# A change to a kernel

A Trainium2 kernel in Tile for eight cores. Each change is traced through the code before it is run; then its result is given, and at the end why.

## The inputs

From the reference program:

~~~python
D_MODEL = 1024
BATCH = 1
SEQ = 512
DEPTH = 2
N_META = 16
BLOCK = 128
WINDOW = 128
ATT_HEADS = 8
ATT_KV_HEADS = 2
HEAD_DIM = 64
SSM_HEADS = 16
SSM_HEAD_DIM = 64
SSM_INNER = SSM_HEADS * SSM_HEAD_DIM
SSM_GROUPS = 2
SSM_STATE = 64
SSM_CONV = 4
CONF_DIM = D_MODEL
CONF_KERNEL = 31
D_FF = 4 * D_MODEL
EPS = 1e-6
LN_EPS = 1e-5
Q_W = ATT_HEADS * HEAD_DIM
KV_W = ATT_KV_HEADS * HEAD_DIM
BC_W = SSM_GROUPS * SSM_STATE
XBC_W = SSM_INNER + 2 * BC_W
S_Q = Q_W
S_K = S_Q + KV_W
S_V = S_K + KV_W
S_Z = S_V + SSM_INNER
S_XBC = S_Z + XBC_W
IN_W = S_XBC + SSM_HEADS
MIX_W = Q_W + SSM_INNER
N_EVEN = (DEPTH + 1) // 2
N_ODD = DEPTH // 2
FRONT_PAD = BLOCK - N_META
kernel_name = "hybrid_swa_ssd_conformer_trunk"
~~~

The reference program's inputs, by name, type and shape, before any split over the cores:

~~~text
x: bfloat16 [1, 512, 1024]
meta_tokens: bfloat16 [16, 1024]
mix_norm_even: bfloat16 [1, 1024]
w_in: bfloat16 [1, 1024, 3088]
ssm_conv_w: bfloat16 [1, 4, 1280]
ssm_conv_b: bfloat16 [1, 1280]
dt_bias: bfloat16 [1, 16]
a_log: bfloat16 [1, 16]
d_skip: bfloat16 [1, 16]
ssm_norm_w: bfloat16 [1, 1024]
q_norm: bfloat16 [1, 64]
k_norm: bfloat16 [1, 64]
sinks: bfloat16 [1, 8]
w_out: bfloat16 [1, 1536, 1024]
mix_norm_odd: bfloat16 [1, 1024]
pw1_w: bfloat16 [1, 1024, 2048]
pw1_b: bfloat16 [1, 2048]
dw_w: bfloat16 [1, 31, 1024]
dw_b: bfloat16 [1, 1024]
ln_g: bfloat16 [1, 1024]
ln_b: bfloat16 [1, 1024]
pw2_w: bfloat16 [1, 1024, 1024]
pw2_b: bfloat16 [1, 1024]
mlp_norm: bfloat16 [2, 1024]
w_up: bfloat16 [2, 1024, 4096]
w_down: bfloat16 [2, 4096, 1024]
~~~

## The kernel

This version passes the check below. Parts that the changes do not touch are left out, as marked.

~~~python
import numpy as np
import ml_dtypes
import concourse.bass as bass
from concourse import mybir
BF = mybir.dt.bfloat16
F32 = mybir.dt.float32
AF = mybir.ActivationFunctionType
OP = mybir.AluOpType
AX = mybir.AxisListType
EPS = 1e-6
LN_EPS = 1e-5
NEG = -1e30
# ... lines 13 to 33 left out
C_ID, C_TRI, C_SEL, C_DIST = 0, 128, 256, 512
# ... lines 35 to 66 left out
R_CWX, R_CWB, R_CBX, R_CBB, R_SN, R_QK, R_GO, R_GM = 0, 4, 8, 9, 10, 11, 12, 13
R_BA, R_BG, R_DWB, R_LNG, R_LNB, R_P2B, R_DW = 15, 16, 17, 18, 19, 20, 21
# ... lines 69 to 71 left out
def kernel(tc, ins, outs):
    nc = tc.nc
    out = outs[0]
    V, S, T, P, D = nc.vector, nc.scalar, nc.tensor, nc.gpsimd, nc.sync
# ... lines 76 to 84 left out
    with ExitStack() as es:
        W = es.enter_context(tc.sbuf_pool(name="wts", bufs=1))
        K = es.enter_context(tc.sbuf_pool(name="keep", bufs=1))
        X = es.enter_context(tc.sbuf_pool(name="tmp", bufs=2))
        RX = es.enter_context(tc.sbuf_pool(name="rx", bufs=3))
        PM = es.enter_context(tc.psum_pool(name="pm", bufs=3))
        PY = es.enter_context(tc.psum_pool(name="py", bufs=1))
        PA = es.enter_context(tc.psum_pool(name="pa", bufs=2))
        PS = es.enter_context(tc.psum_pool(name="ps", bufs=2))
        def dbg(name, ap, shape, dt):
            if DBG:
                t = nc.dram_tensor("dbg_" + name, list(shape), dt)
                nc.sync.dma_start(out=t[tuple(slice(None) for _ in shape)], in_=ap)
# ... lines 98 to 104 stand in the diff
        S.dma_start(out=xt[64:80, :], in_=ins["meta_tokens"][:, :])
        ct = W.tile([128, C_END], BF, name="ct")
        S.dma_start(out=ct[:, 0:256], in_=ctab[:, 0:256])
        gT = K.tile([128, 8], BF, name="gT")
        S.dma_start(out=gT[:], in_=ins["mix_norm_even"][0].rearrange("(k p) -> p k", p=128))
        dw_in = K.tile([31, 128], BF, name="dw_in")
        S.dma_start(out=dw_in[:], in_=ins["dw_w"][0])
        ident = ct[:, C_ID:C_ID + 128]
        tri = ct[:, C_TRI:C_TRI + 128]
# ... lines 114 to 120 left out
        sel2 = W.tile([16, 2, 128], F32, name="sel2")
# ... lines 122 to 127 left out
        S.add_instruction(mybir.InstLoadActFuncSet(act_func_set_id=6, name=nc.get_next_instruction_name(), engine=S.engine))
        def power(o, i, scale, p, bias=None):
# ... lines 130 to 133 left out
        def warm(n, behind=None, cols=512):
            wps = PA.tile([128, 512], F32, name="at", tag="at")
# ... lines 136 to 140 left out
        def beat(f):
            def g(*a, **k):
                m = f(*a, **k)
                beats.append(m)
                return m
            return g
# ... lines 147 to 151 left out
        win = W.tile([128, 8, 578], BF, name="win", tag="win")
# ... lines 153 to 157 left out
        def load_win(idx, gate=None):
            for o, src, w in [offs[i] for i in idx]:
                d = D.dma_start(out=win[:, :, o:o + w], in_=wi[:, :, bass.ds(src, w)])
                if gate is not None:
# ... lines 162 to 168 stand in the diff
        V.tensor_scalar(ssx[:, 2:3], ssx[:, 1:2], 1.0 / 1024, EPS, OP.mult, OP.add)
        power(ssx[:, 3:4], ssx[:, 0:1], 1.0 / 1024, -0.5, bias=ssx[:, 2:3])
        dgx = K.tile([80, 2, 80], BF, name="dgx")
        V.tensor_scalar(dgx[:, 0, :], ident[0:80, 0:80], ssx[:, 3:4], None, OP.mult)
        V.scalar_tensor_tensor(dgx[:, 1, :], ident[0:80, 0:80], ssx[:, 3:4], dgx[:, 0, :], OP.mult, OP.subtract)
# ... lines 174 to 178 left out
        uT = [K.tile([128, 8, 272], BF, name="uTA", tag="partA"), K.tile([128, 8, 256], BF, name="uTB", tag="partB")]
# ... lines 180 to 182 left out
        for i in range(2):
            for j in range(2):
                v_up = V.tensor_tensor(fl[i][:, 4 * j:4 * j + 4, :], up[j][:, :, 32 * i:32 * i + 32], gain_k(j, 32), OP.mult)
        for j in range(2):
            V.tensor_tensor(uT[0][:, 4 * j:4 * j + 4, 0:16], up[j][:, :, 64:80], gain_k(j, 16), OP.mult)
        turn = []
# ... lines 189 to 256 left out
        wup = [W.tile([128, 8, 512], BF, name="wup0"), None]
# ... lines 258 to 261 left out
        def load_mlp(L, i):
            for j in range(4):
                L.append(D.dma_start(out=wup[i][:, 2 * j:2 * j + 2, :], in_=ins["w_up"][i, j * 256:j * 256 + 256, :].rearrange("(k p) f -> p k f", p=128)))
            for j in range(4):
                L.append(D.dma_start(out=wdn[i][:, j:j + 1, :], in_=ins["w_down"][i, j * 128:j * 128 + 128, :].rearrange("(m p) f -> p m f", p=128)))
        def late_loads():
# ... lines 268 to 286 left out
        def paced(L, depth, gate=None):
            for i, d in enumerate(L):
                if i >= depth:
                    after(d, L[i - depth], sync=True)
                elif gate is not None:
                    after(d, gate, sync=True)
# ... lines 293 to 299 left out
        pc = K.tile([128, 24], F32, name="pc")
        after(V.tensor_copy(pc[:, 0:15], pp[:, 0:15]), v_up)
        def col(r):
            return pc[:, r:r + 1]
        V.tensor_scalar(pc[0:64, R_QK:R_QK + 1], pc[0:64, R_QK:R_QK + 1], 0.125, None, OP.mult)
        cdx = K.tile([128, 9, 128], BF, name="cdx")
        for i in (4, 5, 6, 7, 0, 1, 2, 3):
            cdx_last = V.tensor_scalar(cdx[:, i, :], ident, col(R_CWX + i), None, OP.mult)
        after(V.tensor_copy(spf[:, 4:5], sp[:, 4:5]), v_up)
# ... lines 309 to 314 stand in the diff
                V.tensor_copy(bias[:, o + 16:o + 17], sp[:, 4:5])
            sk = K.tile([32, 1], F32, name="sk")
            V.tensor_tensor(sk[:], spf[0:32, 4:5], ident[0:32, 16:17], OP.mult)
            V.tensor_scalar(bias[0:32, D_TM:D_TM + 272], bias[0:32, D_TM:D_TM + 272], sk[:], None, OP.add)
        pc2 = K.tile([128, 6], F32, name="pc2")
        dwd = K.tile([128, 31, 128], BF, name="dwd")
        gl = K.tile([128, 30 + 528], BF, name="gl")
        V.memset(gl[:, 0:30], 0.0)
        def conv_taps():
            pw = PS.tile([128, 64], BF, name="pp", tag="sd")
# ... lines 325 to 333 left out
        xraw = K.tile([128, 3 + 528], BF, name="xraw")
        braw = K.tile([128, 3 + 528], BF, name="braw")
# ... lines 336 to 344 left out
        def residual():
            hp = PM.tile([128, 528], BF, name="hp", tag="mm")
            T.transpose(hp[:, 0:16], xm[:], ident[0:16, 0:16])
            for b in range(4):
                T.transpose(hp[:, 16 + b * 128:144 + b * 128], xr[:, b, :], ident)
            for h in H:
                h.h = X.tile([128, h.nt], F32, name=f"h0{h.s}", tag="hx" + h.s)
                S.copy(h.h[:], hp[:, h.t0:h.t0 + h.nt])
        def sigmoid_of(e, o):
            S.activation(o, e, AF.Exp, scale=-1.0)
# ... lines 355 to 367 stand in the diff
            nt, u = h.nt, uT[h.i]
            ps = PM.tile([128, 272], F32, name="mm", tag="mm")
            for k in range(8):
                m = T.matmul(ps[:, 0:nt], lhsT=win[:, k, o:o + 128], rhs=u[:, k, :], start=k == 0, stop=k == 7)
            return ps[:, 0:nt]
        def stage_qk(h):
            nt, u, s = h.nt, uT[h.i], h.s
            nb = len(h.blk)
# ... lines 376 to 385 stand in the diff
            if h.i == 0:
                V.tensor_copy(kM[:, 0:16], kT[:, 0:16])
                h.kT_op = kT_op
        def stage_vdt(h):
            nt, u, s = h.nt, uT[h.i], h.s
            nb = len(h.blk)
            h.dt = K.tile([128, 3, 2], F32, name="dt" + s)
            h.ahl = K.tile([128, 3, 4], BF, name="ahl" + s)
            if h.i == 0:
                V.memset(h.dt[:, 0, :], 0.0)
            pvt = PM.tile([128, 512], F32, name="mm", tag="mm")
            pv = pvt[:, 0:66 * nb].rearrange("p (b f) -> p b f", b=nb)
            for c, (o, L) in enumerate(h.blk):
                for k in range(8):
                    T.matmul(pv[0:L, c, :], lhsT=u[:, k, o:o + L], rhs=win[:, k, 512:578], start=k == 0, stop=k == 7)
            if h.i == 0:
                S.copy(vt[0:16, 0, 0:64], pv[0:16, 0, 0:64])
# ... lines 403 to 413 stand in the diff
            V.tensor_copy(h.ahl[:, 0:nb, 0:2], ad)
            h.dt_op = V.tensor_tensor(h.ahl[:, 0:nb, 2:4], ad, h.ahl[:, 0:nb, 0:2], OP.subtract)
        def stage_bc(h):
# ... lines 417 to 448 stand in the diff
            nm = K.tile([128, 3], BF, name="nm" + s)
            for c, (o, L) in enumerate(h.blk):
                b = h.b0 + c
                q = h.qT[:, o:o + L]
                kc = kT[:, h.t0 + o:h.t0 + o + L]
# ... lines 454 to 460 left out
                sc = PA.tile([128, 512], F32, name="at", tag="at")
                T.matmul(sc[0:L, 0:n], lhsT=ident[0:L, 0:L], rhs=bias[0:L, bo:bo + n], start=True, stop=True)
                f = 0
                for kk, m in pieces:
# ... lines 465 to 470 stand in the diff
            else:
                T.matmul(sm[0:17, 0:nt].rearrange("p (c f) -> p c f", c=2), lhsT=ident[0:17, 0:17],
                         rhs=bias[0:17, D_TM + 144:D_TM + 272].unsqueeze(1).to_broadcast([17, 2, 128]), start=True, stop=True)
            T.matmul(sm[0:17, 0:nt], lhsT=kM[:], rhs=h.qT[:, 0:nt], start=False, stop=True, skip_group_check=True)
# ... lines 475 to 481 left out
            sT = PA.tile([128, 512], F32, name="at", tag="at")
            if h.i == 0:
                T.matmul(sT[:, 0:384], lhsT=ident, rhs=bias[:, D_TC - 128:D_TC + 256], start=True, stop=True)
            else:
                T.matmul(sT[:, 0:512].rearrange("p (c f) -> p c f", c=2), lhsT=ident,
                         rhs=bias[:, D_TC:D_TC + 256].unsqueeze(1).to_broadcast([128, 2, 256]), start=True, stop=True)
            for i, (c, o, p) in enumerate(slots):
# ... lines 489 to 494 stand in the diff
                beat(T.matmul)(sm[0:17, o:o + L], lhsT=nm[0:L, c:c + 1].to_broadcast([L, 17]), rhs=ident[0:L, 0:L],
                         start=False, stop=True, skip_group_check=True)
                if npc:
                    T.matmul(sT[:, f:f + 128 * npc].rearrange("p (c f) -> p c f", c=npc), lhsT=nm[:, c:c + 1].to_broadcast([128, 128]),
                             rhs=ident.unsqueeze(1).to_broadcast([128, npc, 128]), start=False, stop=True, skip_group_check=True)
                    f += 128 * npc
            pT = X.tile([128, 512], BF, name="pT", tag="pT")
# ... lines 502 to 507 stand in the diff
                beat(T.matmul)(ov[:, o:o + 128], lhsT=vt[:, h.b0 + c - p, :], rhs=pT[:, i * 128:i * 128 + 128],
                         start=False, stop=True, skip_group_check=True)
# ... lines 510 to 515 stand in the diff
            ag(s, h.rxa[:], h.att[:, 0:nt])
            dbg("att" + s, h.att[:, 0:nt], [64, nt], BF)
            dbg("q" + s, h.qT[:, 0:nt], [64, nt], BF)
        def stage_decay(h):
# ... lines 520 to 549 stand in the diff
            T.matmul(y[:, 0:nt], lhsT=cdx[:, 8, :], rhs=h.xs[:, 0:nt], start=True, stop=True)
            groups = [[0], [1, 2]] if h.i == 0 else [[0, 1]]
            for g in groups:
                nc_ = len(g)
                L = h.blk[g[0]][1]
                o0 = h.blk[g[0]][0]
# ... lines 556 to 602 stand in the diff
                    if not (h.i == 1 and i == nc_ - 1):
# ... lines 604 to 609 stand in the diff
            S.mul(h.mx[:, 0:nt], yz[:, 0:nt], col(R_SN))
# ... lines 611 to 622 stand in the diff
                    after(m, behind)
                pay = K.tile([1, n], BF, name="py" + nm)
                S.copy(pay[:], ps[0:1, 0:n])
                return pay[:]
            rx = K.tile([8, n], BF, name="ry" + nm)
            return rx, make
        def row_power(rx, n, lhsT, scale, p, tag):
            ps = PA.tile([128, 512], F32, name="at", tag="at")
# ... lines 631 to 634 left out
        def send_h(h, pay, nm, behind=None):
            n = pay.shape[1]
            h.rx = RX.tile([128, 8, n], BF, name="rh" + nm, tag="rx" + h.s)
            h.rq, make = ssq_rows(h.h[:], n, nm, behind)
            ag(h.s, h.rx[:], pay[:], rows=(h.rq[:], make))
        def stage_wout(h):
            nt = h.nt
            pa = PM.tile([128, 272], F32, name="mm", tag="mm")[:, 0:nt]
# ... lines 643 to 649 stand in the diff
                for r in range(4):
                    T.matmul(ps[g], lhsT=wos[:, 4 * g + r, :], rhs=h.rxs[:, 4 * g + r, :], start=r == 0, stop=r == 3)
            h.wout = rb, ps
        def stage_fin(h, nm, gain, behind=None):
            nt = h.nt
            rb, ps = h.wout
            V.tensor_tensor(rb[0][:, 0:nt], rb[0][:, 0:nt], ps[0], OP.mult)
            V.tensor_tensor(h.h[:], h.h[:], rb[0][:, 0:nt], OP.add)
            hg = X.tile([128, 272], F32, name="hg", tag="hg")[:, 0:nt]
            V.tensor_scalar(hg, h.h[:], gain, None, OP.mult)
            V.tensor_tensor(rb[1][:, 0:nt], rb[1][:, 0:nt], ps[1], OP.mult)
            pay = K.tile([128, nt], BF, name="ph" + nm)
            V.scalar_tensor_tensor(pay[:], rb[1][:, 0:nt], gain, hg, OP.mult, OP.add)
            V.tensor_tensor(h.h[:], h.h[:], rb[1][:, 0:nt], OP.add)
            dbg("h1" + h.s, h.h[:], [128, h.nt], F32)
            send_h(h, pay, nm, behind)
# ... lines 666 to 674 stand in the diff
                for k in range(8):
                    mu = T.matmul(ps, lhsT=wup[layer][:, k, m * 128:(m + 1) * 128], rhs=h.rx[:, k, :], start=k == 0, stop=k == 7)
                    h.up_last = mu
                    if k == 0 and m == ms[0] and behind is not None:
                        after(mu, behind)
                rl = X.tile([128, 272], F32, name="rl", tag="rl")
                if m % 2 == 0:
                    S.activation(rl[:, 0:n], ps, AF.Relu)
                    S.activation(a[:, m, 0:n], rl[:, 0:n], AF.Square)
# ... lines 684 to 689 stand in the diff
            for d in range(8):
                ps = psum_mm(d)[:, 0:n]
                for m in range(4):
                    T.matmul(ps, lhsT=wdn[layer][:, m, d * 128:(d + 1) * 128], rhs=a[:, m, 0:n], start=m == 0, stop=m == 3)
                if d % 2 == 0:
# ... lines 695 to 700 stand in the diff
        def stage_res(h, n, nm, gain, nm2):
            red, rbs = h.red, h.rbs
            hg = X.tile([128, 272], F32, name="hg", tag="hg")[:, 0:n]
            S.mul(hg, h.h[:], gain)
            t = X.tile([128, 272], F32, name="t", tag="t")
            ps = psum_mm(0)[:, 0:n]
            for r in range(8):
                h.red_last = T.matmul(ps, lhsT=ident, rhs=red[:, r, :], start=r == 0, stop=r == 7)
            V.tensor_tensor(t[:, 0:n], ps, rbs[:, 0:n], OP.mult)
            pay = K.tile([128, n], BF, name="ph" + nm2)
            h.pay_op = V.scalar_tensor_tensor(pay[:], t[:, 0:n], gain, hg, OP.mult, OP.add)
            hn = X.tile([128, n], F32, name="hm" + nm, tag="hx" + h.s)
            V.tensor_tensor(hn[:], h.h[:], t[:, 0:n], OP.add)
            h.h = hn
            send_h(h, pay, nm2)
        B2 = [(0, 128), (128, 128)]
        def col2(r):
            return pc2[:, r - R_BA:r - R_BA + 1]
        def conf_params():
            pp2 = PS.tile([128, 64], BF, name="pp2", tag="sd")
            T.transpose(pp2[:, 0:6], prm2[:], ident[0:6, 0:6])
            V.tensor_copy(pc2[:, 0:6], pp2[:, 0:6])
# ... lines 723 to 753 stand in the diff
            pay = K.tile([2, 256], F32, name="pl" + h.s)
            rx = K.tile([16, 256], F32, name="rl" + h.s)
# ... lines 756 to 781 stand in the diff
            ag(h.s, h.rxc[:], sv[:], "R p f -> S p R f")
        def stage_conf2(h, nm, gain):
            o = 16 if h.i == 0 else 0
            h0 = h.h[:, o:o + 256]
            hg = X.tile([128, 272], F32, name="hg", tag="hg")[:, 0:256]
            V.tensor_scalar(hg, h0, col2(R_P2B), gain, OP.add, OP.mult)
            ps = PM.tile([128, 272], F32, name="mm", tag="mm")[:, 0:256]
# ... lines 789 to 796 left out
            send_h(h, pay, nm)
        def stage_turn(h):
            hl = K.tile([128, 2, 256], BF, name="hl" + h.s)
            V.tensor_copy(hl[:, 0, :], h.h[:])
            V.tensor_tensor(hl[:, 1, :], h.h[:], hl[:, 0, :], OP.subtract)
# ... lines 802 to 807 stand in the diff
                T.matmul(ps[:, 256 + b:257 + b], lhsT=h.rq[:, b * 128:b * 128 + 128], rhs=ones[0:8, 0:1], start=True, stop=True)
            V.tensor_copy(hT[:], ps[:, 0:256].rearrange("p (b d) -> p b d", b=2))
            power(rc[:], ps[:, 256:258], 1.0 / 1024, -1.0)
        def stage_last(h):
            h.last = []
            reds = RX.tile([128, 2, 8, 128], BF, name="rd" + h.s, tag="rx" + h.s)
            for b in range(2):
                part = K.tile([128, 8, 128], BF, name=f"pt{b}{h.s}", tag=f"pt{b}")
                for c in range(2):
                    ps = psum_mm(2 * b + c)
# ... lines 818 to 826 stand in the diff
                ps = PA.tile([128, 512], F32, name="at", tag="at")
                for r in range(8):
                    h.red_last = T.matmul(ps[:, 0:128], lhsT=ident, rhs=red[:, r, :], start=r == 0, stop=r == 7)
                fo = K.tile([128, 128], BF, name=f"fo{b}{h.s}")
                V.scalar_tensor_tensor(fo[:], ps[:, 0:128], rc[:, b:b + 1], hT[:, b, :], OP.mult, OP.add)
                ro = ros[:, b]
# ... lines 833 to 899 stand in the diff
~~~

## The check

Each version is built for the chip and then run in the instruction-level simulator with its race detector on. The run must end, and the outputs must be finite and agree with the reference within bounds. A version can fail by a data race, a semaphore race, a deadlock, NaN or inf, wrong values, a read of memory that it has not written, or a refusal by the build. The simulator fills memory that was never written with NaN and refuses most reads of bytes that still belong to an earlier tile. Tile gives a tile its slot at its first write; tiles of one tag take their slots in the order in which the code first writes them, while other ready work may be reordered; a deadlock over slots is found when the kernel is built.

## Change 1, to the kernel above

~~~diff
--- before.py
+++ after.py
@@ -98,7 +98,7 @@
         def after(later, earlier, sync=False):
             cls = mybir.DependencyClass.Sync if sync else mybir.DependencyClass.NoSync
             tc.add_manual_dep(later.ins, earlier.ins.name, mybir.DependencyInfo(cls, mybir.DependencyReason.DATA), reason="order")
-        xt = K.tile([80, 1024], BF, name="xt")
+        xt = K.tile([80, 1024], BF, name="xt", tag="EB")
         x2 = ins["x"][0]
         D.dma_start(out=xt[0:32, :], in_=x2[bass.ds(pid_s * 32, 32), :])
         x_load = D.dma_start(out=xt[32:64, :], in_=x2[bass.ds(pid_s * 32 + 256, 32), :])
@@ -162,7 +162,7 @@
                     after(d, gate, sync=True)
             return d
         load_win((4, 5, 6, 7))
-        junk = K.tile([80, 1024], BF, name="junk")
+        junk = K.tile([80, 1024], BF, name="junk", tag="EA")
         ssx = K.tile([80, 4], F32, name="ssx")
         S.activation(junk[:, 0:560], xt[:, 0:560], AF.Square, accum_out=ssx[:, 0:1])
         V.scalar_tensor_tensor(junk[:, 560:], xt[:, 560:], 1.0, xt[:, 560:], OP.mult, OP.mult, accum_out=ssx[:, 1:2])
@@ -309,6 +309,8 @@
         after(V.tensor_tensor(cdx[:, 8, :].rearrange("p (h d) -> p h d", h=2), ident.rearrange("p (h d) -> p h d", h=2),
                               sp[:, 5:7].unsqueeze(2).to_broadcast([128, 2, 64]), OP.mult), v_up)
         bias = K.tile([128, D_END], BF, name="bias")
+        neg = K.tile([128, 128], BF, name="neg")
+        after(V.tensor_scalar(neg[:], tri, 1.0, -NEG, OP.subtract, OP.mult), v_up)
         def make_bias(kT_op):
             after(V.tensor_scalar(bias[:], ct[:, C_DIST:C_END], tb[:, 0:1], None, OP.mult), kT_op)
             for o in (D_M1, D_M2, D_M0):
@@ -355,13 +357,18 @@
             S.activation(o, o, AF.Ln, bias=1.0)
             return S.activation(o, o, AF.Exp, scale=-1.0)
         def silu_from(ps, outs_, n, fbias, nm):
-            c = X.tile([128, 272], F32, name="c" + nm, tag="gg")[:, 0:n]
-            e = X.tile([128, 272], F32, name="e" + nm, tag="th")[:, 0:n]
+            c = X.tile([128, 272], F32, name="c" + nm, tag="sc", bufs=4)[:, 0:n]
+            e = X.tile([128, 272], F32, name="e" + nm, tag="se", bufs=4)[:, 0:n]
             if fbias is None:
                 V.tensor_scalar(c, ps, -43.0, None, OP.max)
             else:
                 V.tensor_scalar(c, ps, fbias, -43.0, OP.add, OP.max)
-            sigmoid_of(c, e)
+            yield
+            S.activation(e, c, AF.Exp, scale=-1.0)
+            yield
+            S.activation(e, e, AF.Ln, bias=1.0)
+            yield
+            S.activation(e, e, AF.Exp, scale=-1.0)
             for o, (p0, p1_) in outs_:
                 V.tensor_tensor(o, c[p0:p1_], e[p0:p1_], OP.mult)
         def proj(h, o):
@@ -376,10 +383,12 @@
             ps = proj(h, 384)
             sq = X.tile([128, 272], BF, name="sq", tag="sq")
             S.activation(sq[:, 0:nt], ps, AF.Square)
+            yield
             ms = PA.tile([128, 512], F32, name="at", tag="at")[:, 0:nt]
             beat(T.matmul)(ms, lhsT=blk64, rhs=sq[:, 0:nt], start=True, stop=True)
             rq = X.tile([128, 272], F32, name="rq", tag="rq")
             power(rq[:, 0:nt], ms, 1.0, -0.5)
+            yield
             h.qT = K.tile([64, 272], BF, name="qT" + s)
             V.scalar_tensor_tensor(h.qT[:, 0:nt], ps[0:64], pc[0:64, R_QK:R_QK + 1], rq[0:64, 0:nt], OP.mult, OP.mult)
             kT_op = V.scalar_tensor_tensor(kT[:, h.t0:h.t0 + nt], ps[64:128], pc[64:128, R_QK:R_QK + 1], rq[64:128, 0:nt], OP.mult, OP.mult)
@@ -403,11 +412,13 @@
                 V.tensor_tensor(h.dt[0:16, 0, :], pv[0:16, 0, 64:66], spf[0:16, 0:2], OP.add)
             S.copy(vt[:, h.b0 + nb - 2:h.b0 + nb, 0:64], pv[:, nb - 2:nb, 0:64])
             V.tensor_tensor(h.dt[:, nb - 2:nb, :], pv[:, nb - 2:nb, 64:66], spf[:, 0:2].unsqueeze(1).to_broadcast([128, 2, 2]), OP.add)
+            yield
             d = h.dt[:, 0:nb, :]
             e1 = X.tile([128, 3, 2], F32, name="e1", tag="e1")[:, 0:nb, :]
             S.activation(e1, d, AF.Abs)
             S.activation(e1, e1, AF.Exp, scale=-1.0)
             S.activation(e1, e1, AF.Ln, bias=1.0)
+            yield
             V.scalar_tensor_tensor(d, d, 0.0, e1, OP.max, OP.add)
             ad = X.tile([128, 3, 2], F32, name="ad", tag="ad")[:, 0:nb, :]
             V.tensor_tensor(ad, d, na[:].unsqueeze(1).to_broadcast([128, nb, 2]), OP.mult)
@@ -417,32 +428,30 @@
             nt, u, s = h.nt, uT[h.i], h.s
             nb = len(h.blk)
             ps = proj(h, 256)
-            h.gate = S.copy(braw[:, 3 + h.t0:3 + h.t0 + nt], ps)
+            S.copy(braw[:, 3 + h.t0:3 + h.t0 + nt], ps)
         def stage_x(h):
             nt, u, s = h.nt, uT[h.i], h.s
             nb = len(h.blk)
             ps = proj(h, 128)
-            V.tensor_copy(xraw[:, 3 + h.t0:3 + h.t0 + nt], ps)
-        def stage_sconv(h):
-            nt, u, s = h.nt, uT[h.i], h.s
-            nb = len(h.blk)
-            h.Bt = K.tile([64, 272], BF, name="Bt" + s)
-            h.Ct = K.tile([64, 272], BF, name="Ct" + s)
-            h.xs = K.tile([128, 272], BF, name="xs" + s)
+            S.copy(xraw[:, 3 + h.t0:3 + h.t0 + nt], ps)
+        def stage_sconv(h, part):
+            nt, s = h.nt, h.s
+            if part == "b":
+                h.Bt = K.tile([64, 272], BF, name="Bt" + s)
+                h.Ct = K.tile([64, 272], BF, name="Ct" + s)
+                outs_, c0, raw, b = [(h.Bt[:, 0:nt], (0, 64)), (h.Ct[:, 0:nt], (64, 128))], 4, braw, R_CBB
+            else:
+                h.xs = K.tile([128, 272], BF, name="xs" + s)
+                outs_, c0, raw, b = [(h.xs[:, 0:nt], (0, 128))], 0, xraw, R_CBX
             ps = PM.tile([128, 272], F32, name="mm", tag="mm")[:, 0:nt]
             for k in range(4):
-                beat(T.matmul)(ps, lhsT=cdx[:, 4 + k, :], rhs=braw[:, h.t0 + k:h.t0 + k + nt], start=k == 0, stop=k == 3)
-            silu_from(ps, [(h.Bt[:, 0:nt], (0, 64)), (h.Ct[:, 0:nt], (64, 128))], nt, col(R_CBB), "b")
-            ps = PM.tile([128, 272], F32, name="mm", tag="mm")[:, 0:nt]
-            for k in range(4):
-                beat(T.matmul)(ps, lhsT=cdx[:, k, :], rhs=xraw[:, h.t0 + k:h.t0 + k + nt], start=k == 0, stop=k == 3)
-            silu_from(ps, [(h.xs[:, 0:nt], (0, 128))], nt, col(R_CBX), "x")
+                T.matmul(ps, lhsT=cdx[:, c0 + k, :], rhs=raw[:, h.t0 + k:h.t0 + k + nt], start=k == 0, stop=k == 3)
+            yield from silu_from(ps, outs_, nt, col(b), part + s)
         def stage_z(h):
-            nt, u, s = h.nt, uT[h.i], h.s
-            nb = len(h.blk)
+            nt, s = h.nt, h.s
             ps = proj(h, 0)
             h.sz = K.tile([128, 272], F32, name="sz" + s)
-            silu_from(ps, [(h.sz[:, 0:nt], (0, 128))], nt, None, "z")
+            yield from silu_from(ps, [(h.sz[:, 0:nt], (0, 128))], nt, None, "z" + s)
         def stage_att(h):
             s, nt = h.s, h.nt
             nb = len(h.blk)
@@ -465,6 +474,7 @@
                     beat(T.matmul)(sc[0:L, f:f + m], lhsT=q, rhs=kk, start=False, stop=True, skip_group_check=True)
                     f += m
                 V.tensor_reduce(nm[0:L, c:c + 1], sc[0:L, 0:n], AX.X, OP.max, negate=True)
+                yield
             sm = PA.tile([128, 512], F32, name="at", tag="at")
             if h.i == 0:
                 T.matmul(sm[0:17, 0:nt], lhsT=ident[0:17, 0:17], rhs=bias[0:17, D_TM:D_TM + 272], start=True, stop=True)
@@ -489,6 +499,7 @@
                 k0 = h.t0 + o - 128 * p
                 beat(T.matmul)(sT[:, i * 128:i * 128 + 128], lhsT=kT[:, k0:k0 + 128], rhs=h.qT[:, o:o + 128],
                          start=False, stop=True, skip_group_check=True)
+            yield
             f = 0
             for c, (o, L) in enumerate(h.blk):
                 npc = min(h.b0 + c, 2)
@@ -502,6 +513,7 @@
             pM = X.tile([32, 272], BF, name="pM", tag="pM")
             S.activation(pM[0:17, 0:nt], sm[0:17, 0:nt], AF.Exp)
             S.activation(pT[:, 0:128 * ns], sT[:, 0:128 * ns], AF.Exp)
+            yield
             ov = PA.tile([128, 512], F32, name="at", tag="at")
             T.matmul(ov[:, 0:nt], lhsT=vt[0:17, 0, :], rhs=pM[0:17, 0:nt], start=True, stop=True)
             for i, (c, o, p) in enumerate(slots):
@@ -510,6 +522,7 @@
             rr = X.tile([64, 272], F32, name="rr", tag="rr")
             S.activation(rr[:, 0:nt], ov[64:128, 0:nt], AF.Ln)
             S.activation(rr[:, 0:nt], rr[:, 0:nt], AF.Exp, scale=-1.0)
+            yield
             h.att = K.tile([64, 272], BF, name="att" + s)
             V.tensor_tensor(h.att[:, 0:nt], ov[0:64, 0:nt], rr[:, 0:nt], OP.mult)
             h.rxa = K.tile([64, 8, h.nt], BF, name="rxa" + s)
@@ -520,30 +533,40 @@
             cum = PS.tile([128, 512], F32, name="sd", tag="sd")
             s = h.s
             h.decay = {}
+            todo = []
             for g in [[0], [1, 2]] if h.i == 0 else [[0, 1]]:
                 nc_ = len(g)
                 L = h.blk[g[0]][1]
                 c0 = g[0]
-                bc = PA.tile([128, 512], F32, name="at", tag="at")[:, 0:nc_ * 2 * L].rearrange("p (c h l) -> p c h l", c=nc_, h=2)
+                if L == 16:
+                    bct = cum[:, 64:96]
+                else:
+                    bct = PA.tile([128, 512], F32, name="at", tag="at")[:, 0:512]
+                bc = bct.rearrange("p (c h l) -> p c h l", c=nc_, h=2)
+                cbp = cum[:, 8 * len(h.decay):]
+                for lo in range(2):
+                    T.matmul(cbp[0:L, 0:2 * nc_].rearrange("p (c h) -> p c h", c=nc_), lhsT=tri[0:L, 0:L],
+                             rhs=h.ahl[0:L, c0:c0 + nc_, 2 * lo:2 * lo + 2], start=not todo and lo == 0, stop=True, skip_group_check=True)
                 for i in range(nc_):
                     for hd in range(2):
                         for lo in range(2):
                             T.matmul(bc[:, i, hd, :], lhsT=h.ahl[0:L, c0 + i, 2 * lo + hd:2 * lo + hd + 1].to_broadcast([L, 128]),
-                                     rhs=tri[0:L, 0:L], start=lo == 0, stop=lo == 1)
-                cbp = cum[:, 8 * len(h.decay):]
-                for lo in range(2):
-                    T.matmul(cbp[0:L, 0:2 * nc_].rearrange("p (c h) -> p c h", c=nc_), lhsT=tri[0:L, 0:L],
-                             rhs=h.ahl[0:L, c0:c0 + nc_, 2 * lo:2 * lo + 2], start=lo == 0, stop=lo == 1)
-                nac = X.tile([128, 4], F32, name="nac", tag="nac")
+                                     rhs=tri[0:L, 0:L], start=L == 128 and i + hd + lo == 0, stop=True, skip_group_check=True)
+                nac = X.tile([128, 4], F32, name="nac", tag=f"nac{L}")
                 V.tensor_scalar(nac[0:L, 0:2 * nc_], cbp[0:L, 0:2 * nc_], -1.0, None, OP.mult)
-                E = (K if h.i else X).tile([128, 2, 2, 128], F32, name="E" + s, tag="E" + s)[:, 0:nc_, :, 0:L]
+                E = K.tile([128, nc_, 2, L], F32, name=f"E{L}" + s, tag=("E16" if L == 16 else "EA" if h.i == 0 else "EB"))
+                Ec = K.tile([64, nc_, 2, L], F32, name=f"Ec{L}" + s)
+                h.decay[c0] = (E, Ec)
+                S.activation(Ec, bc[0:64], AF.Exp)
+                todo.append((L, nc_, bc, nac, E))
+            yield
+            for L, nc_, bc, nac, E in todo:
+                for i in range(nc_):
+                    T.matmul(bc[0:L, i], lhsT=ident[0:L, 0:L], rhs=neg[0:L, 0:L].unsqueeze(1).to_broadcast([L, 2, L]),
+                             start=False, stop=True, skip_group_check=True)
                 for i in range(nc_):
                     for hd in range(2):
-                        V.tensor_scalar(E[0:L, i, hd, :], bc[0:L, i, hd, :], nac[0:L, 2 * i + hd:2 * i + hd + 1], 0.0, OP.add, OP.min)
-                S.activation(E[0:L], E[0:L], AF.Exp)
-                Ec = (K if h.i else X).tile([64, 2, 2, 128], F32, name="Ec" + s, tag="Ec" + s)[:, 0:nc_, :, 0:L]
-                S.activation(Ec, bc[0:64], AF.Exp)
-                h.decay[c0] = (E, Ec)
+                        S.activation(E[0:L, i, hd, :], bc[0:L, i, hd, :], AF.Exp, bias=nac[0:L, 2 * i + hd:2 * i + hd + 1])
         def stage_ssd(h):
             s, nt = h.s, h.nt
             y = PY.tile([128, 512], F32, name="y", tag="y")
@@ -556,47 +579,47 @@
                 c0 = g[0]
                 first = h.i == 0 and c0 == 0
                 E, Ec = h.decay[c0]
+                tp = PS.tile([128, 2, 256], BF, name="sd", tag="sd")
+                for i in range(nc_):
+                    o = o0 + i * L
+                    T.transpose(tp[0:L, i, 128:192], h.Bt[:, o:o + L], ident[0:64, 0:64])
+                    T.transpose(tp[0:L, i, 0:128], h.xs[:, o:o + L], ident)
                 cbp = PS.tile([128, 512], F32, name="sd", tag="sd")
                 for i in range(nc_):
                     o = o0 + i * L
-                    beat(T.matmul)(cbp[0:L, i * 128:i * 128 + L], lhsT=h.Bt[:, o:o + L], rhs=h.Ct[:, o:o + L], start=True, stop=True)
-                cbm = X.tile([128, 2, 128], F32, name="cbm", tag="cbm")[:, 0:nc_, 0:L]
-                V.tensor_tensor(cbm[0:L], cbp[0:L, 0:256].rearrange("p (c l) -> p c l", c=2)[:, 0:nc_, 0:L],
-                                tri[0:L, 0:L].unsqueeze(1).to_broadcast([L, nc_, L]), OP.mult)
-                Wt = X.tile([128, 2, 2, 128], BF, name="Wt", tag="Wt")[:, 0:nc_, :, 0:L]
-                V.tensor_tensor(Wt[0:L], E[0:L], cbm[0:L].unsqueeze(2).to_broadcast([L, nc_, 2, L]), OP.mult)
-                tp = PS.tile([128, 2, 256], BF, name="sd", tag="sd")
-                for i in range(nc_):
-                    o = o0 + i * L
-                    T.transpose(tp[0:L, i, 0:128], h.xs[:, o:o + L], ident)
-                    beat(T.transpose)(tp[0:L, i, 128:192], h.Bt[:, o:o + L], ident[0:64, 0:64])
-                xdt = X.tile([128, 2, 2, 64], BF, name="xdt", tag="xdt")[:, 0:nc_]
+                    T.matmul(cbp[0:L, i * 128:i * 128 + L], lhsT=h.Bt[:, o:o + L], rhs=h.Ct[:, o:o + L], start=True, stop=True)
+                xdt = K.tile([128, nc_, 2, 64], BF, name=f"xdt{L}" + s)
                 dtb = h.dt[0:L, c0:c0 + nc_, :].unsqueeze(3).to_broadcast([L, nc_, 2, 64])
                 V.tensor_tensor(xdt[0:L], tp[0:L, 0:nc_, 0:128].rearrange("p c (h d) -> p c h d", h=2), dtb, OP.mult)
-                Bk = X.tile([128, 2, 64], BF, name="Bk", tag="Bk")[:, 0:nc_]
+                Bk = K.tile([128, nc_, 64], BF, name=f"Bk{L}" + s)
                 S.copy(Bk[0:L], tp[0:L, 0:nc_, 128:192])
-                xw = X.tile([128, 2, 2, 64], BF, name="xw", tag="xw")[:, 0:nc_]
+                xw = K.tile([128, nc_, 2, 64], BF, name=f"xw{L}" + s)
                 V.tensor_tensor(xw[0:L], xdt[0:L], E[0:L, :, :, L - 1:L].to_broadcast([L, nc_, 2, 64]), OP.mult)
+                Wt = K.tile([128, nc_, 2, L], BF, name=f"Wt{L}" + s)
+                V.tensor_tensor(Wt[0:L], E[0:L], cbp[0:L, 0:256].rearrange("p (c l) -> p c l", c=2)[:, 0:nc_, 0:L].unsqueeze(2).to_broadcast([L, nc_, 2, L]), OP.mult)
+                yield
                 if not first:
-                    CE = X.tile([64, 2, 2, 128], BF, name="CE", tag="CE")[:, 0:nc_, :, 0:L]
+                    CE = K.tile([64, nc_, 2, L], BF, name="CE" + s)
                     V.tensor_tensor(CE, Ec, h.Ct[:, o0:o0 + nc_ * L].rearrange("p (c l) -> p c l", c=nc_).unsqueeze(2).to_broadcast([64, nc_, 2, L]), OP.mult)
+                yield
                 sp_ = PS.tile([128, 512], F32, name="sd", tag="sd")
                 for i in range(nc_):
-                    beat(T.matmul)(sp_[0:64, i * 128:i * 128 + 128], lhsT=Bk[0:L, i, :], rhs=xw[0:L, i].rearrange("p h d -> p (h d)"), start=True, stop=True)
+                    T.matmul(sp_[0:64, i * 128:i * 128 + 128], lhsT=Bk[0:L, i, :], rhs=xw[0:L, i].rearrange("p h d -> p (h d)"), start=True, stop=True)
                 for i in range(nc_):
                     o = o0 + i * L
                     for hd in range(2):
                         pr = slice(hd * 64, hd * 64 + 64)
-                        beat(T.matmul)(y[pr, o:o + L], lhsT=xdt[0:L, i, hd, :], rhs=Wt[0:L, i, hd, :], start=False, stop=True, skip_group_check=True)
+                        T.matmul(y[pr, o:o + L], lhsT=xdt[0:L, i, hd, :], rhs=Wt[0:L, i, hd, :], start=False, stop=True, skip_group_check=True)
+                yield
                 for i in range(nc_):
                     o = o0 + i * L
                     if not first:
                         for hd in range(2):
                             pr = slice(hd * 64, hd * 64 + 64)
-                            beat(T.matmul)(y[pr, o:o + L], lhsT=self_sb[0][:, pr], rhs=CE[:, i, hd, :], start=False, stop=True, skip_group_check=True)
+                            T.matmul(y[pr, o:o + L], lhsT=self_sb[0][:, pr], rhs=CE[:, i, hd, :], start=False, stop=True, skip_group_check=True)
                     if first:
                         V.tensor_copy(st[:], sp_[0:64, 0:128])
-                    else:
+                    elif not (h.i == 1 and i == nc_ - 1):
                         for hd in range(2):
                             pr = slice(hd * 64, hd * 64 + 64)
                             V.scalar_tensor_tensor(st[:, pr], st[:, pr], Ec[:, i, hd, L - 1:L], sp_[0:64, i * 128 + hd * 64:i * 128 + hd * 64 + 64], OP.mult, OP.add)
@@ -604,6 +627,7 @@
                         sb = X.tile([64, 128], BF, name="sb", tag="sb")
                         V.tensor_copy(sb[:], st[:])
                         self_sb[0] = sb
+                    yield
             yz = K.tile([128, 272], F32, name="yz" + s)
             V.tensor_tensor(yz[:, 0:nt], y[:, 0:nt], h.sz[:, 0:nt], OP.mult)
             h.mx = K.tile([128, 272], BF, name="mx" + s)
@@ -611,12 +635,13 @@
             h.rxs = RX.tile([128, 8, nt], BF, name="rxs" + s, tag="rx" + s)
             h.ry, make = ssq_rows(yz[:, 0:nt], nt, "y" + s)
             ag(s, h.rxs[:], h.mx[:, 0:nt], rows=(h.ry[:], make))
-            dbg("ssm" + s, h.mx[:, 0:nt], [128, nt], BF)
         self_sb = [None]
         def ssq_rows(src, n, nm, behind=None):
+            mid = mids.pop(nm, "")
             def make():
                 sq = X.tile([128, 272], BF, name="sq", tag="sq")
                 S.activation(sq[:, 0:n], src, AF.Square)
+                go(mid)
                 ps = PS.tile([128, 512], F32, name="sd", tag="sd") if nm[0] == "y" else PA.tile([128, 512], F32, name="at", tag="at")
                 m = T.matmul(ps[0:1, 0:n], lhsT=ones[:, 0:1], rhs=sq[:, 0:n], start=True, stop=True)
                 if behind is not None:
@@ -643,7 +668,9 @@
             for r in range(8):
                 T.matmul(pa, lhsT=woa[:, r, :], rhs=h.rxa[:, r, :], start=r == 0, stop=r == 7)
             V.tensor_tensor(h.h[:], h.h[:], pa, OP.add)
+            yield
             rb = [row_power(h.ry, nt, ct[0:8, C_SEL + 128 * g:C_SEL + 128 * g + 128], 1.0 / 512, -0.5, f"rb{g}") for g in range(2)]
+            yield
             ps = []
             for g in range(2):
                 ps.append(PM.tile([128, 272], F32, name="mm", tag="mm")[:, 0:nt])
@@ -666,9 +693,9 @@
         def psum_mm(i):
             pool, tag = ((PM, "mm"), (PS, "sd"), (PY, "y"), (PM, "mm"), (PS, "sd"))[i % 5]
             return pool.tile([128, 512], F32, name=tag, tag=tag)
-        def stage_up(h, layer, n, ms=range(4), behind=None):
-            if ms[0] == 0:
-                h.a = X.tile([128, 4, 272], BF, name="a", tag="a")
+        def stage_up(h, layer, n, behind=None):
+            ms = range(4)
+            h.a = X.tile([128, 4, 272], BF, name="a", tag="a")
             a = h.a
             for m in ms:
                 ps = psum_mm(m)[:, 0:n]
@@ -684,6 +711,7 @@
                 else:
                     V.tensor_scalar(rl[:, 0:n], ps, 0.0, None, OP.max)
                     V.tensor_tensor(a[:, m, 0:n], rl[:, 0:n], rl[:, 0:n], OP.mult)
+                yield
         def stage_down(h, layer, n, nm):
             a = h.a
             part = K.tile([128, 8, n], BF, name="part" + nm, tag="part" + h.s)
@@ -695,6 +723,8 @@
                     S.copy(part[:, d, :], ps)
                 else:
                     V.tensor_copy(part[:, d, :], ps)
+                if d < 7:
+                    yield
             h.rbs = row_power(h.rq, n, ones[0:8, :], 1.0 / 1024, -1.0, "rb0")
             h.red = RX.tile([128, 8, n], BF, name="red" + nm, tag="rx" + h.s)
             ag(h.s, h.red[:], part[:], "R p S f -> S p R f", "rearrange")
@@ -723,31 +753,36 @@
         def stage_conf1(h):
             n = h.nt
             rbs = row_power(h.rq, n, ones[0:8, :], 1.0 / 1024, -0.5, "rb0")
+            yield
             pg = PM.tile([128, 272], F32, name="mm", tag="mm")[:, 0:n]
             for k in range(8):
                 m = T.matmul(pg, lhsT=wp1[:, k, 128:256], rhs=h.rx[:, k, :], start=k == 0, stop=k == 7)
                 if k == 0:
                     h.conf_first = m
+            gg = X.tile([128, 272], F32, name="gg", tag="gg")[:, 0:n]
+            V.tensor_tensor(gg, pg, rbs[:, 0:n], OP.mult)
+            V.tensor_scalar(gg, gg, col2(R_BG), -43.0, OP.add, OP.max)
+            yield
             pa = PM.tile([128, 272], F32, name="mm", tag="mm")[:, 0:n]
             for k in range(8):
                 T.matmul(pa, lhsT=wp1[:, k, 0:128], rhs=h.rx[:, k, :], start=k == 0, stop=k == 7)
-            gg = X.tile([128, 272], F32, name="gg", tag="gg")[:, 0:n]
-            th = X.tile([128, 272], F32, name="eg", tag="th")[:, 0:n]
-            V.tensor_tensor(gg, pg, rbs[:, 0:n], OP.mult)
-            V.tensor_scalar(gg, gg, col2(R_BG), -43.0, OP.add, OP.max)
-            sigmoid_of(gg, th)
             aa = X.tile([128, 272], F32, name="aa", tag="aa")[:, 0:n]
             V.tensor_tensor(aa, pa, rbs[:, 0:n], OP.mult)
-            h.gl_op = V.scalar_tensor_tensor(gl[:, 30 + h.t0:30 + h.t0 + n], aa, col2(R_BA), th, OP.add, OP.mult)
+            th = X.tile([128, 272], F32, name="eg", tag="th")[:, 0:n]
+            sigmoid_of(gg, th)
+            V.scalar_tensor_tensor(gl[:, 30 + h.t0:30 + h.t0 + n], aa, col2(R_BA), th, OP.add, OP.mult)
         def stage_conv(h):
             ps = PM.tile([128, 272], F32, name="mm", tag="mm")[:, 0:256]
             t1 = (16, 272)[h.i]
             for k in range(31):
                 T.matmul(ps, lhsT=dwd[:, k, :], rhs=gl[:, t1 + k:t1 + k + 256], start=k == 0, stop=k == 30)
+                if k in (10, 20):
+                    yield
             h.c = K.tile([128, 256], BF, name="c" + h.s)
             V.tensor_scalar(h.c[:], ps, col2(R_DWB), None, OP.add)
             sq = X.tile([128, 272], BF, name="sq", tag="sq")
             S.activation(sq[:, 0:256], ps, AF.Square, bias=col2(R_DWB))
+            yield
             pst = PS.tile([128, 512], F32, name="sd", tag="sd")
             T.matmul(pst[0:2, 0:256], lhsT=e01[:, 0, :], rhs=h.c[:], start=True, stop=False)
             T.matmul(pst[0:2, 0:256], lhsT=e01[:, 1, :], rhs=sq[:, 0:256], start=False, stop=True)
@@ -756,26 +791,26 @@
             S.copy(pay[:], pst[0:2, 0:256])
             ag(h.s, rx[:], pay[:], "R p f -> S (R p) f")
             h.rxl = rx
-        def stage_ln(h, behind=None):
+        def stage_ln(h):
             rx = h.rxl
             pm = PA.tile([128, 512], F32, name="at", tag="at")
-            m = T.matmul(pm[:, 0:256], lhsT=sel2[:, 0, :], rhs=rx[:], start=True, stop=True)
+            T.matmul(pm[:, 0:256], lhsT=sel2[:, 0, :], rhs=rx[:], start=True, stop=True)
             T.matmul(pm[:, 256:512], lhsT=sel2[:, 1, :], rhs=rx[:], start=True, stop=True)
-            if behind is not None:
-                after(m, behind.pw2_last)
+            yield
             m2 = X.tile([128, 272], F32, name="rb1", tag="rb1")[:, 0:256]
             S.activation(m2, pm[:, 0:256], AF.Square)
             t = X.tile([128, 272], F32, name="gg", tag="gg")[:, 0:256]
-            d = V.tensor_tensor(t, h.c[:], pm[:, 0:256], OP.subtract)
-            if behind is not None:
-                after(d, behind.pay_op)
             V.tensor_tensor(m2, pm[:, 256:512], m2, OP.subtract)
             V.tensor_scalar(m2, m2, 0.0, None, OP.max)
+            V.tensor_tensor(t, h.c[:], pm[:, 0:256], OP.subtract)
             power(m2, m2, 1.0, -0.5, bias=ec[:, 2:3])
+            yield
             th = X.tile([128, 272], F32, name="el", tag="th")[:, 0:256]
             V.scalar_tensor_tensor(t, t, col2(R_LNG), m2, OP.mult, OP.mult)
             V.tensor_scalar(t, t, col2(R_LNB), -43.0, OP.add, OP.max)
+            yield
             sigmoid_of(t, th)
+            yield
             sv = K.tile([128, 256], BF, name="sv" + h.s)
             V.tensor_tensor(sv[:], t, th, OP.mult)
             h.rxc = RX.tile([128, 8, 256], BF, name="rxc" + h.s, tag="rx" + h.s)
@@ -802,6 +837,7 @@
             h.hT = hT = K.tile([128, 2, 128], F32, name="hT" + h.s)
             h.rc = rc = K.tile([128, 2], F32, name="rc" + h.s)
             ps = PA.tile([128, 512], F32, name="at", tag="at")
+            yield
             for b in range(2):
                 for lo in range(2):
                     T.matmul(ps[:, b * 128:b * 128 + 128], lhsT=hl[:, lo, b * 128:b * 128 + 128], rhs=ident, start=lo == 0, stop=lo == 1)
@@ -818,9 +854,12 @@
                     for m in range(4):
                         T.matmul(ps[:], lhsT=h.a[:, m, b * 128:b * 128 + 128], rhs=wdn[1][:, m, c * 512:c * 512 + 512], start=m == 0, stop=m == 3)
                     (S.copy if c == 0 else V.tensor_copy)(part[:, 4 * c:4 * c + 4, :], ps[:].rearrange("p (r d) -> p r d", r=4))
+                    if c == 0:
+                        yield
                 red = reds[:, b]
                 ag(h.s + "ab"[b], red, part[:], "R p S f -> S p R f", "rearrange")
                 h.last.append((b, red, h.hT, h.rc))
+                yield
         def stage_out(h):
             ros = RX.tile([128, 2, 8, 128], BF, name="ro" + h.s, tag="rx" + h.s)
             for b, red, hT, rc in h.last:
@@ -833,67 +872,50 @@
                 ag(h.s + "cd"[b], ro, fo[:], "R p j -> S p R j")
                 t0 = h.i * 256 + b * 128
                 D.dma_start(out=out[0, t0:t0 + 128, :], in_=ro.rearrange("p r j -> p (r j)"))
-        def mixer(h):
-            stage_att(h)
-            stage_ssd(h)
-        def res0(h):
-            stage_res(h, h.nt, "1" + h.s, col(R_GO), "2" + h.s)
-        def pw2(h):
-            stage_conf2(h, "3" + h.s, pc[:, R_GM + 1:R_GM + 2])
+                yield
         A, B = H
-        stage_qk(A)
-        stage_vdt(A)
-        stage_bc(A)
-        stage_x(A)
-        make_bias(A.dt_op)
-        stage_qk(B)
-        stage_vdt(B)
-        L = late_loads()
-        paced(L, 3)
-        stage_decay(A)
-        stage_att(A)
-        stage_sconv(A)
-        stage_bc(B)
-        stage_x(B)
-        stage_decay(B)
-        stage_z(A)
-        stage_ssd(A)
-        stage_sconv(B)
-        stage_z(B)
-        residual()
-        wup[1] = W.tile([128, 8, 512], BF, name="wup1", tag="win")
-        L2 = []
-        load_mlp(L2, 1)
-        paced(L[-1:] + L2, 1)
-        stage_att(B)
-        stage_wout(A)
-        stage_ssd(B)
-        conf_params()
-        stage_wout(B)
-        stage_fin(A, "1A", col(R_GM))
-        stage_up(A, 0, A.nt, (0, 1))
-        stage_fin(B, "1B", col(R_GM), A.up_last)
-        stage_up(A, 0, A.nt, (2, 3))
-        stage_down(A, 0, A.nt, "1A")
-        stage_up(B, 0, B.nt, (0, 1))
-        res0(A)
-        stage_up(B, 0, B.nt, (2, 3), A.red_last)
-        stage_down(B, 0, B.nt, "1B")
-        stage_conf1(A)
-        res0(B)
-        stage_conv(A)
-        stage_conf1(B)
-        stage_ln(A)
-        stage_conv(B)
-        pw2(A)
-        stage_ln(B, A)
-        stage_turn(A)
-        stage_up(A, 1, 256)
-        pw2(B)
-        stage_last(A)
-        stage_turn(B)
-        stage_up(B, 1, 256, (0, 1))
-        stage_out(A)
-        stage_up(B, 1, 256, (2, 3), A.red_last)
-        stage_last(B)
-        stage_out(B)
+        def loads():
+            L = late_loads()
+            paced(L, 3)
+            wup[1] = None
+            h_loads.append(L)
+        def loads1():
+            wup[1] = W.tile([128, 8, 512], BF, name="wup1", tag="win")
+            L2 = []
+            load_mlp(L2, 1)
+            paced(h_loads[0][-1:] + L2, 1)
+        h_loads = []
+        mids = {}
+        made = {
+            "qk": stage_qk, "vdt": stage_vdt, "bc": stage_bc, "x": stage_x, "z": stage_z,
+            "b": lambda h: stage_sconv(h, "b"), "sx": lambda h: stage_sconv(h, "x"),
+            "dec": stage_decay, "att": stage_att, "ssd": stage_ssd, "wout": stage_wout,
+            "fin": lambda h: stage_fin(h, "1" + h.s, col(R_GM)),
+            "up0": lambda h: stage_up(h, 0, h.nt), "dn0": lambda h: stage_down(h, 0, h.nt, "1" + h.s),
+            "res": lambda h: stage_res(h, h.nt, "1" + h.s, col(R_GO), "2" + h.s),
+            "conf": stage_conf1, "conv": stage_conv, "ln": stage_ln,
+            "pw": lambda h: stage_conf2(h, "3" + h.s, pc[:, R_GM + 1:R_GM + 2]),
+            "turn": stage_turn, "up1": lambda h: stage_up(h, 1, 256), "last": stage_last, "out": stage_out,
+            "bias": lambda h: make_bias(h.dt_op), "load": lambda h: loads(), "load1": lambda h: loads1(),
+            "resid": lambda h: residual(), "par": lambda h: conf_params(),
+        }
+        live = {}
+        def go(script):
+            for w in script.split():
+                w, _, n = w.partition("*")
+                for _ in range(int(n or 1)):
+                    if w not in live:
+                        live[w] = made[w[:-1]]({"A": A, "B": B}[w[-1]]) or iter(())
+                    next(live[w], None)
+        PE, ACT, DVE = mybir.EngineType.PE, mybir.EngineType.Activation, mybir.EngineType.DVE
+        with tc.manual_schedule(engines={PE, ACT, DVE}):
+            go("qkA bcA qkA xA bA qkA bA qkB sxA bA sxA bA vdtA sxA vdtA bA sxA vdtA biasA")
+            go("decA bcB attA qkB xB decA attA qkB loadA")
+            go("zA attA vdtB zA attA zA zA ssdA bB ssdA vdtB ssdA sxB attA bB ssdA sxB vdtB attA bB sxB decB bB sxB attA decB bB")
+            go("ssdA sxB ssdA ssdA zB attB ssdA zB attB zB ssdA zB ssdA residA load1A attB ssdB")
+            go("ssdB attB woutA ssdB attB ssdB attB ssdB parA")
+            go("woutA ssdB woutA finA")
+            go("woutB woutB up0A up0A woutB finB up0A up0A")
+            go("dn0A*8 up0B up0B resA up0B up0B dn0B*3 confA dn0B*5")
+            go("confA confA confA resB convA convA convA confB convA confB confB lnA confB lnA lnA lnA lnA convB*4")
+            go("pwA lnB lnB turnA up1A turnA up1A lnB up1A lnB up1A lnB lastA*2 pwB turnB lastA*2 turnB up1B*2 outA*2 up1B*2 lastB*4 outB*2")
~~~

### Trace

1. Hunks in order.
- `xt` and `junk` get tags EB and EA in `K`.
- New tile `neg`.
- `silu_from` becomes a generator with tags `sc`, `se` (4 slots).
- `yield`s enter qk, vdt, att, wout, up, down, conf1, conv, ln, turn, last and out.
- bc and x copy on ScalarE; sconv splits into two parts.
- decay: the 16-row block's `bc` moves into `cum` (tag `sd`), the start flags change, and masking goes into PSUM.
- ssd uses `K` tiles and drops the last state update.
- `ssq_rows` gains `go(mid)`.
- The order of work becomes a script under `manual_schedule` for PE, ACT and DVE.

2. EA and EB. `junk` is 1024 bf16 = 2048 bytes; E for A is [128,2,2,128] F32 capped by `nc_=2`, L=128: 512 x 4 = 2048 bytes. `xt` against E for B is also 2048. Does anything read `junk` or `xt` late? Printed readers are the squares and the early norm path; the residual uses `xm` and `xr`. E is first written in decA or decB, after those. Tile orders the reuse, so it closes.

3. `neg` is `(tri - 1) * 1e30`: 0 where tri is 1, -1e30 elsewhere, finite in bf16. The matmul with `ident` adds `neg[s,l]` to `bc[s,l]`, and `exp(bc + nac)` gives 0 in the masked half. The old code clipped at 0 and masked with tri through `cbm`; the result is the same. The bias is an F32 [L,1] pointer, legal on ScalarE. `Wt` then multiplies an SBUF tensor by one PSUM tensor, which VectorE allows.

4. Do the generators run to the end? attA has 3+1+1+1 yields and so needs 7 resumes; the script gives 2 in the decA line and 5 in the next. ssdA has 4+5 yields, needs 10, and gets 4+6. ssdB needs 6 and gets 1+4+1. woutA needs 3 and gets 3 before `finA`. convA needs 4 and gets 4; lnA and lnB need 5 and get 5. A spare resume such as the fifth `bA` returns None harmlessly.

5. Could slots deadlock in the fixed PE order? Tag `at` has two. decA holds `bct` over its yield; attA's first `sc` takes the other and is freed by its reduce, so qkB's `ms` has a slot. attA's fourth step holds `sm` and `sT`; until its fifth step only z, ssd, b, vdt and sx run, and none of them uses `at`. At decB one `at` is `ov`, the other `bct`; attA's seventh step then frees `ov`. For attB, `woutA`'s first step between uses only `mm`. Tag `sd`: `tp` and `cbp` are both read within one ssd step, before `sp_`. Tag `mm`: qkB holds one of three while the others are transient. No cycle appears.

6. Data order. `bB` reads `braw` after bcB; `sxB` reads `xraw` after xB; ssdB runs after ssdA's tenth resume, so `self_sb` and `st` are ready. Skipping the last `st` update for B leaves no reader without a value: `sb` was already not made there. `load1A` writes `wup1` in win's slot after zB's projection, the last reader of `win`.

7. Decay start flags for A, first group. L=16, `todo` empty: `cbp[0:16, 0:2]` is issued with `start=not todo and lo == 0`, True for lo=0. The Trainium skill's PSUM page says a first matmul clears written-bits only over the quadrants its output writes; 16 rows means partitions 0-31. Quadrants 1 to 3 of this bank keep their bits.

8. Next, `bc` at `cum[:, 64:96]`: `start=L == 128 and ...` is False for all four matmuls, which write 128 partitions. In quadrant 0 the bits are clear, so lo=0 overwrites and lo=1 adds. In quadrants 1-3 the first write obeys old bits. `S.activation(Ec, bc[0:64], AF.Exp)` reads partitions 32-63. Is that Ec used? For the first group CE is skipped and `st` is a plain copy, so Ec's values are not used there; a NaN or inf on the way could still matter.

9. Second group, L=128, `todo` has one entry and `len(h.decay)` is 1. `cbp = cum[:, 8:]`, four columns, 128 rows, start False for both lo. No matmul into `cum` has cleared quadrants 1-3. Does anything else close this? The old line had `start=lo == 0` with 128 rows and cleared all four; that line is gone. The `bc` start for L=128 clears its own `at` bank, not this one.

10. Consequence: on a chip, where an earlier tenant of this `sd` slot left bits set at columns 8-11, `cbp` in partitions 32-127 becomes stale + cumulative sum. Then `nac = -cbp` is wrong, E is scaled wrongly, and `Wt`, `xw`, y and `st` follow. Earlier printed tenants of `sd` include `pw` of `conv_taps`, [128,64] bf16, whose 31 taps would span F32 columns 0-15. The transposes and their schedule are left out, so whether bits are set there is not shown. The same page says the bits are otherwise inherited, and all set after init.

11. B: one group of L=128, start True with 128 rows, so all quadrants clear and all columns are good. Its `bc` has one start at `i + hd + lo == 0` with 128 rows; later columns find clear bits and overwrite, then add.

12. Space: the dropped two-slot `X` tiles (E, Ec, cbm, Wt, xdt, Bk, xw, CE), about 17 KB, plus old E and Ec of B, about match the 8704 bytes of `sc` and `se` plus the new `K` tiles. Growth is small.

13. Weighing: slots, order and masking close. Step 9 stays open: A's `cbp` relies on written-bits nobody clears in partitions 32-127. It turns on inherited bits, hence not certain, and the likely form is finite wrong values in A's decay, ahead of a NaN from the unused Ec. The forecast is wrong values.

Verdict before the run: it gives wrong values (chance of passing: 42 in 100).

### Result

The version passed the check.

## Why change 1 passed

A near version deadlocked:

~~~text
concourse.bass_interp.DeadlockException: Deadlock detected!
Tile y_781 (needed by I-782, InstMatmult from kernel.py::573) is waiting for a slot of tag 'y' (without tag= or offset=, a tile's tag is its name) of pool 'py' (bufs=1); all of that tag's slots are held by y_608.
If the tiles on a line above must be live at the same time, raise bufs= for their tag or give some of them another tag.
Core 0, ins I-784, InstMatmult from kernel.py::585 deadlocked waiting for instruction I-782, InstMatmult from kernel.py::573 to start in instruction I-784
[cut]
~~~

From that version to this one:

~~~diff
--- before.py
+++ after.py
@@ -547,10 +547,10 @@
                 for lo in range(2):
                     T.matmul(cbp[0:L, 0:2 * nc_].rearrange("p (c h) -> p c h", c=nc_), lhsT=tri[0:L, 0:L],
-                             rhs=h.ahl[0:L, c0:c0 + nc_, 2 * lo:2 * lo + 2], start=lo == 0, stop=lo == 1)
+                             rhs=h.ahl[0:L, c0:c0 + nc_, 2 * lo:2 * lo + 2], start=not todo and lo == 0, stop=True, skip_group_check=True)
                 for i in range(nc_):
                     for hd in range(2):
                         for lo in range(2):
                             T.matmul(bc[:, i, hd, :], lhsT=h.ahl[0:L, c0 + i, 2 * lo + hd:2 * lo + hd + 1].to_broadcast([L, 128]),
-                                     rhs=tri[0:L, 0:L], start=lo == 0, stop=lo == 1)
+                                     rhs=tri[0:L, 0:L], start=L == 128 and i + hd + lo == 0, stop=True, skip_group_check=True)
                 nac = X.tile([128, 4], F32, name="nac", tag=f"nac{L}")
                 V.tensor_scalar(nac[0:L, 0:2 * nc_], cbp[0:L, 0:2 * nc_], -1.0, None, OP.mult)
@@ -913,5 +913,5 @@
             go("decA bcB attA qkB xB decA attA qkB loadA")
             go("zA attA vdtB zA attA zA zA ssdA bB ssdA vdtB ssdA sxB attA bB ssdA sxB vdtB attA bB sxB decB bB sxB attA decB bB")
-            go("ssdA sxB ssdA ssdA zB attB ssdA zB attB zB ssdA zB ssdB ssdA residA load1A attB")
+            go("ssdA sxB ssdA ssdA zB attB ssdA zB attB zB ssdA zB ssdA residA load1A attB ssdB")
             go("ssdB attB woutA ssdB attB ssdB attB ssdB parA")
             go("woutA ssdB woutA finA")
~~~

The place that could most easily have broken is the one slot of tag `y` in pool `py`, with `bufs=1`. `stage_ssd` opens with a matmul into `y` and reads it last in `V.tensor_tensor(yz[:, 0:nt], y[:, 0:nt], h.sz[:, 0:nt], OP.mult)`, after its final yield. For A there are 4 + 5 = 9 yields, so that read comes in the tenth resume.

The passing script puts that resume before B's first: `zB ssdA zB ssdA residA load1A attB ssdB`. The near version had `ssdB ssdA`, so B started after A's ninth. The message says `y_781` waits for a slot held by `y_608`, and that I-784 waits for I-782 to start. The message names no DVE instruction, but the printed code and script give the rest of the cycle: B's transposes stand behind that matmul on PE, B's `xdt` product needs them on DVE, and A's `yz`, the read that frees the slot, stands behind `xdt` on DVE. The rule comes from the message and the code: under `tc.manual_schedule` engine order is fixed, so a tenant's last reader must not be queued behind work that has to wait for the next tenant's first write.

The neighbouring risk, A's written-bits, did not show in the run.

The trace in hindsight. Steps 10 and 13 went wrong: bits that step 9 rightly found uncleared by any matmul into `cum` became a forecast of wrong values, though the transposes and their schedule were left out of the print. Step 10 took `pw` as a tenant that could leave bits set. `pw` is `[128, 64]` in `BF`; if transposes fill it, as its dtype suggests, the Trainium skill's PSUM page says a 2-byte transpose clears the bank's bits as `first_mm` does, and sets none on its own outputs. The page that step cited therefore argues against the suspicion. What the bits hold on a chip at that point is not run.

Steps 7, 8 and 9 read the flags correctly: `start=not todo and lo == 0` writes 16 rows, so it clears only the first quadrant, and the passing version still has this reliance in A's later group.

Step 5 checked `at`, `sd` and `mm` but never `y`, the tag with one slot. Step 6 did state that ssdB follows ssdA's tenth resume, for `st` and `self_sb`; the same count, set beside `bufs=1`, closes the slot as well.

To carry over. When a fixed script interleaves two halves that share a one-slot PSUM tag, count resumes to show that the first half's last read of the tile is queued before the second half's first write. Before calling inherited written-bits a fault, check whether the bank's last tenant was a 2-byte transpose, which clears them in the quadrants it writes.
